# Two-layer encoder trunk: latent and neighbourhood attention, squared-ReLU MLP, final RMSNorm

A Trainium2 kernel in Tile, and a series of changes to it. Each change is traced through the code, then its result is given.

The kernel keeps the residual stream in two `[P, 2048]` tiles `xt` and runs two layers over it, streaming every weight panel through `raw` tiles that the scalar and vector engines split into a high and a low `F32R` part. `gemm_a` and `gemm_b` accumulate those parts in PSUM for most of the projections and `w_ff1`; `gemm_s` handles `w_out` and `w_ff2` with a 2x2 block product that uses Strassen steps at the indices in `SPAIRS` and gathers its results in up to eight banks `b`. Attention heads, transposes and norms are Python generators held in `pending` and `queued`; `tick()`, `have()` and `drain()` decide where in the instruction stream their next step is emitted. Activations live in 44 shared `slots` buffers and PSUM in eight buffers of tag `bank`; each layer opens `wpool` and `tmp` for its first half and `wpool2` and `tmp2` for its second. Tracked dependences between tile accesses order the engines and DMAs, and a tile waits for a slot until the accessors of an earlier holder have finished.

## The reference

~~~python
import jax, jax.numpy as jnp
from jax import lax
import numpy as np
D_MODEL = 2048
BATCH = 1
SEQ = 256
DEPTH = 2
GRID_W = 64
MLA_HEADS = 8
Q_LORA = 512
KV_LORA = 512
QK_NOPE = 128
QK_ROPE = 64
V_HEAD = 128
ROPE_THETA = 10000.0
Q_BLOCK = 128
NA_HEADS = 8
NA_HEAD_DIM = 128
NA_KH = 8
NA_KW = 16
D_FF = 4 * D_MODEL
EPS = 1e-6
MLA_W = MLA_HEADS * V_HEAD
NA_W = NA_HEADS * NA_HEAD_DIM
IN_WIDTHS = (Q_LORA, KV_LORA, QK_ROPE, NA_W, NA_W, NA_W, D_MODEL, D_MODEL)
IN_SPLITS = tuple(int(v) for v in np.cumsum(IN_WIDTHS)[:-1])
IN_TOTAL = int(sum(IN_WIDTHS))
kernel_name = "hybrid_mla_natten_sqrelu_encoder"
def rmsnorm(x, g):
    xf = x.astype(jnp.float32)
    y = xf * lax.rsqrt(jnp.mean(xf * xf, axis=-1, keepdims=True) + EPS)
    return (y * g.astype(jnp.float32)).astype(x.dtype)
def rope(x, cos, sin):
    x1, x2 = jnp.split(x, 2, axis=-1)
    return jnp.concatenate([x1 * cos - x2 * sin, x2 * cos + x1 * sin], axis=-1)
def mla_attention(q_nope, q_pe, k_nope, k_pe, v):
    B, S, H, _ = q_nope.shape
    nblk = S // Q_BLOCK
    scale = (QK_NOPE + QK_ROPE) ** -0.5
    qn_b = q_nope.reshape(B, nblk, Q_BLOCK, H, QK_NOPE).transpose(1, 0, 2, 3, 4)
    qp_b = q_pe.reshape(B, nblk, Q_BLOCK, H, QK_ROPE).transpose(1, 0, 2, 3, 4)
    def block(args):
        qn, qp = args
        s = (jnp.einsum('bqhd,bkhd->bhqk', qn, k_nope)
             + jnp.einsum('bqhd,bkd->bhqk', qp, k_pe)).astype(jnp.float32) * scale
        p = jax.nn.softmax(s, axis=-1).astype(v.dtype)
        return jnp.einsum('bhqk,bkhd->bqhd', p, v)
    out = lax.map(block, (qn_b, qp_b))
    return out.transpose(1, 0, 2, 3, 4).reshape(B, S, H * V_HEAD)
def neighbourhood_attention(q, k, v, rpb):
    B, S, H, d = q.shape
    rows = S // GRID_W
    kh = min(NA_KH, rows)
    r = jnp.arange(rows)
    row_start = jnp.clip(r - kh // 2, 0, rows - kh)
    row_idx = row_start[:, None] + jnp.arange(kh)[None, :]
    c = jnp.arange(GRID_W)
    col_start = jnp.clip(c - NA_KW // 2, 0, GRID_W - NA_KW)
    col_ok = (c[None, :] >= col_start[:, None]) & (c[None, :] < col_start[:, None] + NA_KW)
    qg = q.reshape(B, rows, GRID_W, H, d)
    kg = k.reshape(B, rows, GRID_W, H, d)[:, row_idx]
    vg = v.reshape(B, rows, GRID_W, H, d)[:, row_idx]
    s = jnp.einsum('brqhd,brikhd->brhqik', qg, kg).astype(jnp.float32) * (d ** -0.5)
    dy = row_idx - r[:, None] + (NA_KH - 1)
    dx = jnp.clip(c[None, :] - c[:, None], -(NA_KW - 1), NA_KW - 1) + (NA_KW - 1)
    bias = rpb.astype(jnp.float32)[:, dy][..., dx]
    bias = bias.transpose(1, 0, 3, 2, 4)
    s = jnp.where(col_ok[:, None, :], s + bias[None], -jnp.inf)
    p = jax.nn.softmax(s.reshape(B, rows, H, GRID_W, kh * GRID_W), axis=-1)
    p = p.reshape(B, rows, H, GRID_W, kh, GRID_W).astype(v.dtype)
    out = jnp.einsum('brhqik,brikhd->brqhd', p, vg)
    return out.reshape(B, S, H * d)
def setup_inputs(seed: int = 0) -> dict:
    key = jax.random.key(seed)
    ks = jax.random.split(key, 16)
    f32 = jnp.float32
    def w(k, shape, fan_in):
        return jax.random.normal(k, shape, f32) * fan_in ** -0.5
    def gain(k, shape):
        return 1.0 + 0.01 * jax.random.normal(k, shape, f32)
    return {
        "x": jax.random.normal(ks[0], (BATCH, SEQ, D_MODEL), f32),
        "norm_mix": gain(ks[1], (DEPTH, D_MODEL)),
        "w_in": w(ks[2], (DEPTH, D_MODEL, IN_TOTAL), D_MODEL),
        "norm_qa": gain(ks[3], (DEPTH, Q_LORA)),
        "w_uq": w(ks[4], (DEPTH, Q_LORA, MLA_HEADS * (QK_NOPE + QK_ROPE)), Q_LORA),
        "norm_kva": gain(ks[5], (DEPTH, KV_LORA)),
        "w_ukv": w(ks[6], (DEPTH, KV_LORA, MLA_HEADS * (QK_NOPE + V_HEAD)), KV_LORA),
        "rpb": 0.02 * jax.random.normal(ks[7], (DEPTH, NA_HEADS, 2 * NA_KH - 1, 2 * NA_KW - 1), f32),
        "w_o_mla": w(ks[8], (DEPTH, MLA_W, D_MODEL), MLA_W),
        "w_o_na": w(ks[9], (DEPTH, NA_W, D_MODEL), NA_W),
        "w_out": w(ks[10], (DEPTH, D_MODEL, D_MODEL), D_MODEL),
        "norm_mlp": gain(ks[11], (DEPTH, D_MODEL)),
        "w_ff1": w(ks[12], (DEPTH, D_MODEL, D_FF), D_MODEL),
        "w_ff2": w(ks[13], (DEPTH, D_FF, D_MODEL), D_FF),
        "norm_final": gain(ks[14], (D_MODEL,)),
    }
def reference(x, norm_mix, w_in, norm_qa, w_uq, norm_kva, w_ukv, rpb, w_o_mla, w_o_na,
              w_out, norm_mlp, w_ff1, w_ff2, norm_final):
    B, S, _ = x.shape
    pos = jnp.arange(S, dtype=jnp.float32)
    inv_freq = 1.0 / (ROPE_THETA ** (jnp.arange(0, QK_ROPE, 2, dtype=jnp.float32) / QK_ROPE))
    ang = pos[:, None] * inv_freq[None, :]
    cos = jnp.cos(ang).astype(x.dtype)
    sin = jnp.sin(ang).astype(x.dtype)
    for l in range(DEPTH):
        u = rmsnorm(x, norm_mix[l])
        proj = u @ w_in[l]
        c_q, c_kv, k_pe, q_na, k_na, v_na, gate_a, gate_b = jnp.split(proj, IN_SPLITS, axis=-1)
        q = (rmsnorm(c_q, norm_qa[l]) @ w_uq[l]).reshape(B, S, MLA_HEADS, QK_NOPE + QK_ROPE)
        kv = (rmsnorm(c_kv, norm_kva[l]) @ w_ukv[l]).reshape(B, S, MLA_HEADS, QK_NOPE + V_HEAD)
        q_nope, q_pe = q[..., :QK_NOPE], q[..., QK_NOPE:]
        k_nope, v = kv[..., :QK_NOPE], kv[..., QK_NOPE:]
        q_pe = rope(q_pe, cos[:, None, :], sin[:, None, :])
        k_pe = rope(k_pe, cos, sin)
        y_a = mla_attention(q_nope, q_pe, k_nope, k_pe, v) @ w_o_mla[l]
        hs = (B, S, NA_HEADS, NA_HEAD_DIM)
        y_b = neighbourhood_attention(q_na.reshape(hs), k_na.reshape(hs), v_na.reshape(hs), rpb[l]) @ w_o_na[l]
        merged = jax.nn.sigmoid(gate_a) * y_a + jax.nn.sigmoid(gate_b) * y_b
        x = x + merged @ w_out[l]
        h = rmsnorm(x, norm_mlp[l]) @ w_ff1[l]
        x = x + jnp.square(jax.nn.relu(h)) @ w_ff2[l]
    return rmsnorm(x, norm_final)
_drawn_inputs = setup_inputs
def setup_inputs(seed=0):
    import zlib
    import numpy as np
    out = dict(_drawn_inputs(seed))
    spreads = {}
    factors = {'norm_mix': 8.0,
     'norm_qa': 8.0,
     'norm_kva': 8.0,
     'rpb': 8.0,
     'norm_mlp': 4.886,
     'norm_final': 5.589}
    for name, (base, spread) in spreads.items():
        noise = np.random.default_rng([zlib.crc32(name.encode()), seed]).standard_normal(out[name].shape)
        drawn = base * np.exp(spread * noise) if base else spread * noise
        out[name] = __import__('jax').numpy.asarray(drawn.astype(out[name].dtype))
    for name, factor in factors.items():
        out[name] = (out[name] * factor).astype(out[name].dtype)
    return out
~~~

## The kernel

This version passes the check below.

~~~python
from contextlib import ExitStack
import concourse.bass as bass
import concourse.tile as tile
from concourse import mybir
from concourse.masks import make_identity
from concourse._compat import with_exitstack
F32 = mybir.dt.float32
F32R = mybir.dt.float32r
AF = mybir.ActivationFunctionType
ALU = mybir.AluOpType
AX = mybir.AxisListType
P = 128
S = 256
D = 2048
DEPTH = 2
LORA = 512
HEADS = 8
NOPE, ROPE, VD = 128, 64, 128
GRID_W = 64
NA_KH, NA_KW = 8, 16
EPS = 1e-6
NEG = -1.0e30
RPB_W = 2 * NA_KW - 1
NC = D // P
C_Q, C_KV, C_KPE, C_QN, C_KN, C_VN, C_GA, C_GB = 0, 512, 1024, 1088, 2112, 3136, 4160, 6208
MLA_SCALE = float((NOPE + ROPE) ** -0.5)
NA_SCALE = float(128 ** -0.5)
G_MIX, G_MLP, G_QA, G_KVA, G_ALL = 0, 2 * NC, 4 * NC, 4 * NC + 8, 4 * NC + 16
NSLOT, SMALL, RBUFS, HBUFS = 44, 8, 3, 4
SPAIRS = (2, 4, 6)
SPACING, LAG1, LAG2 = 6, 13, 3
@with_exitstack
def trunk(ctx: ExitStack, tc: tile.TileContext, x, w_in, w_uq, w_ukv, rpb, w_o_mla, w_o_na,
          w_out, w_ff1, w_ff2, gains, gain_fin, cos, sin, turns, halves, mask, out):
    nc = tc.nc
    const = ctx.enter_context(tc.tile_pool(name="const", bufs=1))
    slots = ctx.enter_context(tc.tile_pool(name="slots", bufs=NSLOT))
    keep = ctx.enter_context(tc.tile_pool(name="keep", bufs=2))
    psum = ctx.enter_context(tc.tile_pool(name="psum", bufs=8, space=bass.MemoryType.PSUM))
    tmp = wpool = None
    hbufs, smalls = HBUFS, SMALL
    def bank():
        return psum.tile([P, 512], F32, tag="bank", name="bank", bufs=8)
    abank = bank
    def pair():
        return slots.tile([P, 512], F32R, tag="slot", name="pair")
    def wide():
        return slots.tile([P, 512], F32, tag="slot", name="wide")
    def small():
        return tmp.tile([P, S], F32, tag="small", name="small", bufs=smalls)
    ident = const.tile([P, P], F32, name="ident")
    make_identity(nc, ident)
    ones = const.tile([P, P], F32, name="ones")
    nc.gpsimd.memset(ones, 1.0)
    mhalf = const.tile([P, 2], F32, name="mhalf")
    nc.gpsimd.memset(mhalf, -0.5)
    g_sb = const.tile([P, G_ALL], F32, name="g_sb")
    nc.scalar.dma_start(g_sb, gains)
    cos_sb = const.tile([P, S], F32, name="cos_sb")
    nc.gpsimd.dma_start(cos_sb, cos)
    sin_sb = const.tile([P, S], F32, name="sin_sb")
    nc.gpsimd.dma_start(sin_sb, sin)
    turn = const.tile([P, P], F32, name="turn")
    nc.gpsimd.dma_start(turn, turns)
    half = const.tile([P, 2], F32, name="half")
    nc.gpsimd.dma_start(half, halves)
    mask_sb = const.tile([P, GRID_W], F32, name="mask_sb")
    nc.gpsimd.dma_start(mask_sb, mask)
    xt = [const.tile([P, D], F32, name=f"xt{t}") for t in range(2)]
    pending, queued, clock = [], [], [0, -100]
    def tick():
        clock[0] += 1
        for i, (ready, gen) in enumerate(pending):
            if ready <= clock[0]:
                advance(i)
                return
        if queued and clock[0] - clock[1] >= SPACING:
            clock[1] = clock[0]
            pending.append((clock[0], queued.pop(0)))
            advance(len(pending) - 1)
    def advance(i):
        gen = pending[i][1]
        lag = next(gen, None)
        if lag is None:
            pending.pop(i)
        else:
            pending[i] = (clock[0] + lag, gen)
    def drain():
        while pending or queued:
            if pending:
                clock[0] = max(clock[0], pending[0][0])
            tick()
    def start(gen, lag):
        pending.append((clock[0] + lag, gen))
    def have(acts, k):
        while acts[k] is None:
            advance(min(range(len(pending)), key=lambda i: pending[i][0]))
        return acts[k]
    def split(dst, src, scale=1.0):
        nc.scalar.activation(dst[:, :S], src, AF.Copy, scale=scale)
        if isinstance(scale, float) and scale == 1.0:
            nc.vector.tensor_tensor(dst[:, S:], src, dst[:, :S].bitcast(F32), op=ALU.subtract)
        else:
            nc.vector.scalar_tensor_tensor(dst[:, S:], src, scale, dst[:, :S].bitcast(F32),
                                           op0=ALU.mult, op1=ALU.subtract)
    def weights(w, nk, c0, n, before=None):
        step = 2 if before else 4
        for k0 in range(0, nk, 2):
            if before:
                before(k0)
            if k0 % step == 0:
                raw = wpool.tile([P, 2048], F32, tag="raw", name="raw", bufs=RBUFS)
                raw = raw[:, :step * n].rearrange("p (k n) -> p k n", n=n)
                nc.sync.dma_start(raw, w[k0 * P:(k0 + step) * P, c0:c0 + n].rearrange("(k p) n -> p k n", p=P))
            if hbufs == 3:
                if k0 % 4 == 0:
                    his = wpool.tile([P, 2048], F32R, tag="hi", name="hi", bufs=hbufs)
                    los = wpool.tile([P, 2048], F32R, tag="lo", name="lo", bufs=hbufs)
                    his, los = (t[:, :4 * n].rearrange("p (k n) -> p k n", n=n) for t in (his, los))
                    nc.scalar.copy(his, raw)
                    nc.vector.tensor_tensor(los, raw, his.bitcast(F32), op=ALU.subtract)
                yield k0, his[:, k0 % 4:k0 % 4 + 2], los[:, k0 % 4:k0 % 4 + 2]
                continue
            hi = wpool.tile([P, 1024], F32R, tag="hi", name="hi", bufs=hbufs)
            lo = wpool.tile([P, 1024], F32R, tag="lo", name="lo", bufs=hbufs)
            hi, lo = (t[:, :2 * n].rearrange("p (k n) -> p k n", n=n) for t in (hi, lo))
            src = raw[:, k0 % step:k0 % step + 2]
            nc.scalar.copy(hi, src)
            nc.vector.tensor_tensor(lo, src, hi.bitcast(F32), op=ALU.subtract)
            yield k0, hi, lo
    def weights_twice(w, nk, c0, n):
        raw = wpool.tile([P, 2048], F32, tag="raw", name="raw", bufs=RBUFS)
        raw = raw[:, :nk * n].rearrange("p (k n) -> p k n", n=n)
        nc.sync.dma_start(raw, w[:nk * P, c0:c0 + n].rearrange("(k p) n -> p k n", p=P))
        for k0 in range(0, nk, 8):
            hi = wpool.tile([P, 1024], F32R, tag="hi", name="hi", bufs=hbufs)
            lo = wpool.tile([P, 1024], F32R, tag="lo", name="lo", bufs=hbufs)
            hi, lo = (t.rearrange("p (k e n) -> p k e n", e=2, n=n) for t in (hi, lo))
            src = raw[:, k0:k0 + 8]
            for e in range(2):
                nc.scalar.copy(hi[:, :, e], src)
                nc.vector.tensor_tensor(lo[:, :, e], src, hi[:, :, e].bitcast(F32), op=ALU.subtract)
            hi, lo = (t.rearrange("p k e n -> p k (e n)") for t in (hi, lo))
            yield k0, hi, lo
    def mm_b(ps, wh, wl, a, first, last):
        nc.tensor.matmul(ps, wh, a, start=first, stop=False)
        nc.tensor.matmul(ps[:, :S], wl, a[:, :S], start=False, stop=last)
    def mm_a(ps, a, t, wh, wl, first, last):
        nc.tensor.matmul(ps, a[:, t * P:(t + 1) * P], wh, start=first, stop=False)
        nc.tensor.matmul(ps, a[:, t * P:(t + 1) * P], wl, start=False, stop=False)
        nc.tensor.matmul(ps, a[:, S + t * P:S + (t + 1) * P], wh, start=False, stop=last)
    def mm_3(ps, ah, al, bh, bl, first, last):
        nc.tensor.matmul(ps, ah, bh, start=first, stop=False)
        nc.tensor.matmul(ps, ah, bl, start=False, stop=False)
        nc.tensor.matmul(ps, al, bh, start=False, stop=last)
    def whole(ps):
        h = small()
        nc.scalar.copy(h, ps[:, S:])
        t = small()
        nc.vector.tensor_tensor(t, ps[:, :S], h, op=ALU.add)
        return t
    def gemm_a(w, c0, acts, evac):
        nk = len(acts)
        ps = [bank() for _ in range(2)]
        for k0, wh, wl in weights(w, nk, c0, 512):
            for t in range(2):
                for k in range(k0, k0 + 2):
                    mm_a(ps[t], have(acts, k), t, wh[:, k - k0], wl[:, k - k0], k == 0, k == nk - 1)
                tick()
        for t in range(2):
            evac(t, ps[t])
    def gemm_b(w, c0, acts, evac, before=None, ahead=None):
        nk = len(acts)
        ps = [bank() for _ in range(4)]
        for k0, wh, wl in weights(w, nk, c0, 512, before):
            for m in range(4):
                ms = slice(m * P, (m + 1) * P)
                for k in range(2):
                    mm_b(ps[m], wh[:, k, ms], wl[:, k, ms], have(acts, k0 + k), k0 + k == 0, k0 + k == nk - 1)
                tick()
        if ahead:
            ahead()
        for m in range(4):
            evac(m, ps[m])
    def rows_of(col):
        dg = [keep.tile([P, P], F32, tag="diag", name="diag", bufs=4) for _ in range(2)]
        for t in range(2):
            nc.vector.tensor_scalar_mul(dg[t], ident, col[:, t:t + 1])
        yield 5
        pb = abank()
        for t in range(2):
            nc.tensor.matmul(pb[:, t * P:(t + 1) * P], ones, dg[t], start=True, stop=True)
        row = keep.tile([P, S], F32, tag="rrow", name="rrow", bufs=4)
        nc.vector.tensor_copy(row, pb[:, :S])
        return row
    def root(v, width, name):
        nc.vector.tensor_scalar(v, v, 1.0 / width, EPS, op0=ALU.mult, op1=ALU.add)
        col = keep.tile([P, 2], F32, tag="rcol", name=name, bufs=6)
        nc.gpsimd.tensor_tensor(col, v, mhalf, op=ALU.pow)
        return col
    class Norm:
        def __init__(self, width):
            self.width, self.acc = width, None
        def add(self, t):
            if self.acc is None:
                self.acc = tmp.tile([P, S], F32, tag="acc", name="acc", bufs=2)
                nc.scalar.activation(self.acc, t, AF.Square)
                return
            sq = small()
            nc.scalar.activation(sq, t, AF.Square)
            nc.vector.tensor_tensor(self.acc, self.acc, sq, op=ALU.add)
        def scales(self):
            ps = abank()
            for t in range(2):
                nc.tensor.matmul(ps[:, 2 * t:2 * t + 2], self.acc[:, t * P:(t + 1) * P], ones[:, :2],
                                 start=True, stop=True)
            v = keep.tile([P, 2], F32, tag="var", name="var", bufs=2)
            nc.vector.tensor_copy(v, ps[:, 0:4:2])
            self.col = root(v, self.width, "col")
            self.row = yield from rows_of(self.col)
    class RowNorm:
        def __init__(self):
            self.sums = keep.tile([P, 2, 4], F32, tag="sums", name="sums", bufs=2)
        def add(self, t, c4):
            junk = keep.tile([P, 512], F32, tag="junk", name="junk", bufs=1)
            nc.scalar.activation(junk, xt[t][:, c4 * 512:(c4 + 1) * 512], AF.Square,
                                 accum_out=self.sums[:, t, c4:c4 + 1])
        def scale(self):
            v = keep.tile([P, 2], F32, tag="var", name="var", bufs=2)
            nc.vector.tensor_reduce(v, self.sums, axis=AX.X, op=ALU.add)
            self.col = root(v, D, "col")
        def scales(self):
            self.scale()
            self.half = keep.tile([P, 2], F32, tag="rcol", name="half", bufs=6)
            nc.vector.tensor_scalar_mul(self.half, self.col, 0.5)
            self.row = yield from rows_of(self.col)
    def operand(f, strassen):
        a11, a21, a12, a22, s1, s2, s3, s4 = (f[:, i] for i in range(8))
        if strassen:
            nc.vector.tensor_tensor(s1, a21, a22, op=ALU.add)
            nc.vector.tensor_tensor(s2, s1, a11, op=ALU.subtract)
            nc.vector.tensor_tensor(s4, a12, s2, op=ALU.subtract)
            nc.vector.tensor_tensor(s3, a21, a11, op=ALU.subtract)
        hi, lo = [], []
        for i in range(0, 8 if strassen else 4, 4):
            src = f[:, i:i + 4].rearrange("p a q -> p (a q)")
            h, lw = pair(), pair()
            nc.scalar.copy(h, src)
            nc.vector.tensor_tensor(lw, src, h.bitcast(F32), op=ALU.subtract)
            hi += [h[:, i * P:(i + 1) * P] for i in range(4)]
            lo += [lw[:, i * P:(i + 1) * P] for i in range(4)]
        return hi, lo
    def turned_pair(src, c, dst, j):
        tp = abank()
        for i in range(2):
            for t in range(2):
                nc.tensor.transpose(tp[:, (2 * i + t) * P:(2 * i + t + 1) * P],
                                    src(t)[:, (2 * c + i) * P:(2 * c + i + 1) * P], ident)
        f = tmp.tile([P, 8, P], F32, tag="f", name="f", bufs=2)
        nc.scalar.activation(f[:, :4].rearrange("p a q -> p (a q)"), tp, AF.Copy, scale=0.5)
        dst[j] = operand(f, j in SPAIRS)
        return
        yield
    def gemm_s(w, c0, acts, evac):
        n = len(acts)
        b = {}
        count = {}
        total = {i: 0 for i in range(1, 9)}
        for j in range(n):
            for i in (range(1, 8) if j in SPAIRS else (2, 3, 4, 4 + 4)):
                total[i] += 3 if j in SPAIRS else 6
        def mm3(i, ah, al, wh, wl):
            if i not in b:
                b[i], count[i] = bank(), 0
            for x, y in ((ah, wh), (ah, wl), (al, wh)):
                count[i] += 1
                nc.tensor.matmul(b[i], x, y, start=count[i] == 1, stop=count[i] == total[i])
        def parts(src):
            hi = wpool.tile([P, 2048], F32R, tag="hi", name="hi", bufs=3)[:, :src.shape[-1]]
            lo = wpool.tile([P, 2048], F32R, tag="lo", name="lo", bufs=3)[:, :src.shape[-1]]
            nc.scalar.copy(hi, src)
            nc.vector.tensor_tensor(lo, src, hi.bitcast(F32), op=ALU.subtract)
            return [(hi[:, i:i + 512], lo[:, i:i + 512]) for i in range(0, src.shape[-1], 512)]
        for j in range(n):
            raw = wpool.tile([P, 2048], F32, tag="raw", name="raw", bufs=RBUFS)
            nc.sync.dma_start(raw.rearrange("p (k n) -> p k n", n=1024),
                              w[2 * j * P:(2 * j + 2) * P, c0:c0 + 1024].rearrange("(k p) n -> p k n", p=P))
            if j not in SPAIRS:
                ws = parts(raw)
                for k in range(2):
                    left, right = ws[2 * k:2 * k + 2]
                    ah, al = have(acts, j)
                    for i, t, side in ((2, 0, right), (3, 0, left), (4, 1, right), (8, 1, left)):
                        mm3(i, ah[2 * k + t], al[2 * k + t], *side)
                        if t:
                            tick()
                continue
            if j == SPAIRS[0]:
                drain()
            b12, b11, b22, b21 = (raw[:, i:i + 512] for i in range(0, 2048, 512))
            ts = wpool.tile([P, 4, 512], F32, tag="t", name="t", bufs=2)
            t1, t3, t2, t4 = (ts[:, i] for i in range(4))
            nc.vector.tensor_tensor(ts[:, :2], b12.rearrange("p (a n) -> p a n", a=1).to_broadcast([P, 2, 512]),
                                    raw[:, 512:1536].rearrange("p (a n) -> p a n", a=2), op=ALU.subtract)
            nc.vector.tensor_tensor(t2, b22, t1, op=ALU.subtract)
            nc.vector.tensor_tensor(t4, b21, t2, op=ALU.subtract)
            w11, w22, w21 = parts(raw[:, 512:])
            w1, w3, w2, w4 = parts(ts.rearrange("p a n -> p (a n)"))
            (a11, _, a12, a22, s1, s2, s3, s4), low = have(acts, j)
            (l11, _, l12, l22, r1, r2, r3, r4) = low
            mm3(1, a11, l11, *w11)
            mm3(2, a12, l12, *w21)
            tick()
            mm3(3, s4, r4, *w22)
            mm3(5, s1, r1, *w1)
            tick()
            mm3(7, s3, r3, *w3)
            mm3(6, s2, r2, *w2)
            tick()
            mm3(4, a22, l22, *w4)
        evac(b)
    def turned(src, c4, dst, scale):
        for c in range(0, 4, 2):
            tp = abank()
            for i in range(2):
                for t in range(2):
                    nc.tensor.transpose(tp[:, (2 * i + t) * P:(2 * i + t + 1) * P],
                                        src(t)[:, (c + i) * P:(c + i + 1) * P], ident)
            for i in range(2):
                a = pair()
                split(a, tp[:, i * S:(i + 1) * S], scale(4 * c4 + c + i))
                dst[4 * c4 + c + i] = a
            yield 1
    def turned_x(c4, dst, g0):
        return turned(lambda t: xt[t][:, c4 * 512:(c4 + 1) * 512], c4, dst, lambda c: g_sb[:, g0 + c:g0 + c + 1])
    def normed(norm, src, g):
        a = pair()
        split(a, src, g_sb[:, g:g + 1])
        norm.add(src)
        return a
    def rope(t, put):
        pr = abank()[:, :S]
        nc.tensor.matmul(pr, turn, t, start=True, stop=True)
        u = small()
        nc.vector.tensor_tensor(u, pr, sin_sb, op=ALU.mult)
        nc.vector.tensor_tensor(t, t, cos_sb, op=ALU.mult)
        nc.vector.tensor_tensor(t, t, u, op=ALU.add)
        put(t)
        return
        yield
    def softmax_pv(s, scale, vt, j, put):
        nmx = tmp.tile([P, 2], F32, tag="nmx", name="nmx", bufs=4)
        nc.vector.tensor_reduce(nmx, s, axis=AX.X, op=ALU.max, negate=True)
        if scale != 1.0:
            nms = tmp.tile([P, 2], F32, tag="nmx", name="nms", bufs=4)
            nc.vector.tensor_scalar_mul(nms, nmx, scale)
            nmx = nms
        p = tmp.tile([P, 2, S], F32, tag="sp", name="p", bufs=3)
        sm = tmp.tile([P, 2], F32, tag="sm", name="sm", bufs=4)
        for b in range(2):
            nc.scalar.activation(p[:, b], s[:, b], AF.Exp, bias=nmx[:, b:b + 1], scale=scale,
                                 accum_out=sm[:, b:b + 1])
        inv = tmp.tile([P, 2], F32, tag="inv", name="inv", bufs=4)
        nc.vector.reciprocal(inv, sm)
        for b in range(2):
            nc.vector.tensor_scalar_mul(p[:, b], p[:, b], inv[:, b:b + 1])
        yield LAG1
        pt = abank().rearrange("p (k q) -> p k q", k=2)
        for k in range(2):
            for b in range(2):
                nc.tensor.transpose(pt[:, k, b * P:(b + 1) * P], p[:, b, k * P:(k + 1) * P], ident)
        pp = tmp.tile([P, 2, 512], F32R, tag="pp", name="pp", bufs=2)
        nc.scalar.copy(pp[:, :, :S], pt)
        nc.vector.tensor_tensor(pp[:, :, S:], pt, pp[:, :, :S].bitcast(F32), op=ALU.subtract)
        yield LAG2
        po = abank()[:, :S]
        js = slice(j * P, (j + 1) * P)
        for k in range(2):
            mm_3(po, vt[k][0][:, js], vt[k][1][:, js], pp[:, k, :S], pp[:, k, S:], k == 0, k == 1)
        o = pair()
        split(o, po)
        put(o)
    def values(ps, col, t):
        vh = slots.tile([P, 512], F32R, tag="slot", name="vh")
        vl = slots.tile([P, 512], F32R, tag="slot", name="vl")
        nc.scalar.activation(vh, ps, AF.Copy, scale=col[:, t:t + 1])
        nc.vector.scalar_tensor_tensor(vl, ps, col[:, t:t + 1], vh.bitcast(F32),
                                       op0=ALU.mult, op1=ALU.subtract)
        return vh, vl
    def to_pair(norm, dst):
        def evac(m, ps):
            t = whole(ps)
            nc.vector.tensor_tensor(t, t, norm.row, op=ALU.mult)
            dst[m] = pair()
            split(dst[m], t)
        return evac
    def na_head(l, h, q, k, vt, put):
        mb = tmp.tile([P, 6, GRID_W], F32, tag="mb", name="mb", bufs=2)
        for e in range(2):
            src = rpb[l, h, 5 - e]
            nc.gpsimd.dma_start(
                mb[e * 64:(e + 1) * 64],
                bass.AP(tensor=src.tensor, offset=src.offset + 15,
                        ap=[[RPB_W - 1, GRID_W], [GRID_W * RPB_W, 6], [1, GRID_W]]))
        nc.gpsimd.tensor_tensor(mb, mb, mask_sb.rearrange("p (o k) -> p o k", o=1).to_broadcast(
            [P, 6, GRID_W]), op=ALU.add)
        ps_s = abank().rearrange("p (b k) -> p b k", b=2)
        for b in range(2):
            mm_3(ps_s[:, b], q[:, b * P:(b + 1) * P], q[:, S + b * P:S + (b + 1) * P],
                 k[:, :S], k[:, S:], True, True)
        s = tmp.tile([P, 2, S], F32, tag="sp", name="s", bufs=3)
        for b in range(2):
            nc.vector.scalar_tensor_tensor(
                s[:, b], ps_s[:, b], NA_SCALE, mb[:, 2 - 2 * b:6 - 2 * b].rearrange("p i k -> p (i k)"),
                op0=ALU.mult, op1=ALU.add)
        yield from softmax_pv(s, 1.0, vt, h % 4, put)
    def mla_head(h, qn, qr, kn, ke, vt, put):
        ps_s = abank().rearrange("p (b k) -> p b k", b=2)
        for b in range(2):
            bs, ls = slice(b * P, (b + 1) * P), slice(S + b * P, S + (b + 1) * P)
            mm_3(ps_s[:, b], qn[:, bs], qn[:, ls], kn[:, :S], kn[:, S:], True, False)
            mm_3(ps_s[:, b], qr[0][:, bs], qr[0][:, ls], ke[:, :S], ke[:, S:], False, True)
        yield from softmax_pv(ps_s, MLA_SCALE, vt, h % 2, put)
    def key_pe(ke):
        def put(t):
            for e in range(2):
                ke[e] = pair()
                split(ke[e], t, half[:, e:e + 1])
        return put
    def query_pe(qr):
        def put(t):
            qr[0] = pair()
            split(qr[0], t)
        return put
    def setter(dst, h):
        def put(o):
            dst[h] = o
        return put
    norm = RowNorm()
    xg = [None] * NC
    def load(c4):
        for t in range(2):
            queue = nc.sync if c4 == 0 else nc.scalar
            queue.dma_start(xt[t][:, c4 * 512:(c4 + 1) * 512], x[t * P:(t + 1) * P, c4 * 512:(c4 + 1) * 512])
    def enter(k0):
        if k0 == 0:
            load(0)
        if 2 <= k0 <= 6:
            load(k0 // 2)
        if k0 % 4 == 0:
            enter.gen = turned_x(k0 // 4, xg, G_MIX)
            for t in range(2):
                norm.add(t, k0 // 4)
        next(enter.gen)
    for l in range(DEPTH):
        half_a = ExitStack()
        hbufs, smalls = HBUFS, SMALL
        wpool = half_a.enter_context(tc.tile_pool(name="wpool", bufs=4, reuse_waits="tile"))
        tmp = half_a.enter_context(tc.tile_pool(name="tmp", bufs=2, reuse_waits="tile"))
        wi = w_in[l]
        mix = norm
        def scaled(mix=mix, first=l == 0):
            if first:
                start(mix.scales(), 0)
            if not hasattr(mix, "row"):
                drain()
        att_na, ke = [None] * HEADS, [None] * 2
        for g in range(2):
            qn, kn = [None] * 4, [None] * 4
            gemm_b(wi, C_QN + g * 512, xg, to_pair(mix, qn), enter if l == g == 0 else None,
                   scaled if g == 0 else None)
            gemm_b(wi, C_KN + g * 512, xg, to_pair(mix, kn))
            ps = [bank() for _ in range(2)]
            for k0, wh, wl in weights(wi, NC, C_VN + g * 512, 512):
                for t in range(2):
                    for k in range(k0, k0 + 2):
                        mm_a(ps[t], xg[k], t, wh[:, k - k0], wl[:, k - k0], k == 0, k == NC - 1)
                    tick()
                    tick()
            vt = [values(ps[t], mix.col, t) for t in range(2)]
            for j in range(4):
                h = g * 4 + j
                queued.append(na_head(l, h, qn[j], kn[j], vt, setter(att_na, h)))
        nq, nkv = Norm(LORA), Norm(LORA)
        cq, ckv = [None] * 4, [None] * 4
        def latent(dst, n, g0):
            def evac(m, ps):
                t = whole(ps)
                nc.vector.tensor_tensor(t, t, mix.row, op=ALU.mult)
                dst[m] = normed(n, t, g0 + m)
            return evac
        gemm_b(wi, C_Q, xg, latent(cq, nq, G_QA + 4 * l))
        start(nq.scales(), 10)
        gemm_b(wi, C_KV, xg, latent(ckv, nkv, G_KVA + 4 * l))
        start(nkv.scales(), 10)
        ps = bank()
        for k0, wh, wl in weights_twice(wi, NC, C_KPE, ROPE):
            for k in range(8):
                mm_b(ps, wh[:, k], wl[:, k], xg[k0 + k], k0 + k == 0, k0 + k == NC - 1)
        t = whole(ps)
        nc.vector.tensor_tensor(t, t, mix.row, op=ALU.mult)
        start(rope(t, key_pe(ke)), 4)
        part = {}
        def gate(th):
            def evac(t, ps):
                th[t] = tmp.tile([P, 512], F32, tag="th", name="th", bufs=4)
                nc.scalar.activation(th[t], ps, AF.Tanh, scale=mix.half[:, t:t + 1])
            return evac
        for c4 in range(4):
            th = [None] * 2
            def merge(t, ps):
                part[t, c4] = wide()
                nc.vector.scalar_tensor_tensor(part[t, c4], th[t], 1.0, ps, op0=ALU.add, op1=ALU.mult)
            gemm_a(wi, C_GB + c4 * 512, xg, gate(th))
            if c4 == 0:
                drain()
            gemm_a(w_o_na[l], c4 * 512, att_na, merge)
        att = [None] * HEADS
        for g in range(4):
            qn, kn, qr = [None] * 2, [None] * 2, [None]
            wk = [(wh[:, k], wl[:, k]) for _, wh, wl in weights(w_uq[l], 4, g * 384, 384) for k in range(2)]
            ps = bank()
            for k in range(4):
                mm_b(ps, wk[k][0][:, 2 * NOPE:], wk[k][1][:, 2 * NOPE:], cq[k], k == 0, k == 3)
            tick()
            t = whole(ps)
            nc.vector.tensor_tensor(t, t, nq.row, op=ALU.mult)
            start(rope(t, query_pe(qr)), 3)
            for m in range(2):
                ps = bank()
                ms = slice(m * NOPE, (m + 1) * NOPE)
                for k in range(4):
                    mm_b(ps, wk[k][0][:, ms], wk[k][1][:, ms], cq[k], k == 0, k == 3)
                    if k % 2:
                        tick()
                to_pair(nq, qn)(m, ps)
            wk = [(wh[:, k], wl[:, k]) for _, wh, wl in weights(w_ukv[l], 4, g * 512, 512) for k in range(2)]
            for m in range(2):
                ps = bank()
                ms = slice(m * 256, m * 256 + NOPE)
                for k in range(4):
                    mm_b(ps, wk[k][0][:, ms], wk[k][1][:, ms], ckv[k], k == 0, k == 3)
                    if k % 2:
                        tick()
                to_pair(nkv, kn)(m, ps)
            vv = lambda w: w.rearrange("p (h x) -> p h x", x=NOPE + VD)[:, :, NOPE:]
            vt = []
            for t in range(2):
                ps = bank()[:, :2 * VD]
                for k in range(4):
                    mm_a(ps, ckv[k], t, vv(wk[k][0]), vv(wk[k][1]), k == 0, k == 3)
                    if k % 2:
                        tick()
                v = pair()
                split(v, ps, nkv.col[:, t:t + 1])
                vt.append((v[:, :S], v[:, S:]))
            for j in range(2):
                h = g * 2 + j
                queued.append(mla_head(h, qn[j], qr, kn[j], ke[j], vt, setter(att, h)))
        mg = [None] * (NC // 2)
        for c4 in range(4):
            th = [None] * 2
            def merge(t, ps):
                m = part[t, c4]
                nc.vector.scalar_tensor_tensor(th[t], th[t], 1.0, ps, op0=ALU.add, op1=ALU.mult)
                nc.vector.tensor_tensor(m, m, th[t], op=ALU.add)
            gemm_a(wi, C_GA + c4 * 512, xg, gate(th))
            if c4 == 0:
                drain()
            gemm_a(w_o_mla[l], c4 * 512, att, merge)
        drain()
        half_a.close()
        last = l == DEPTH - 1
        half_b = ExitStack()
        hbufs, smalls = 3, 3
        wpool = half_b.enter_context(tc.tile_pool(name="wpool2", bufs=4, reuse_waits="tile"))
        tmp = half_b.enter_context(tc.tile_pool(name="tmp2", bufs=2, reuse_waits="tile"))
        for c4 in range(4):
            for c in range(2):
                start(turned_pair(lambda t, c4=c4: part[t, c4], c, mg, 2 * c4 + c), 0)
        def residual(g, n=None, then=None):
            def put(x, u):
                nc.vector.tensor_tensor(x, x, u, op=ALU.add)
            def evac(b):
                x11, x12, x21, x22 = (xt[t][:, g * 1024 + 512 * side:g * 1024 + 512 * side + 512]
                                      for t, side in ((0, 1), (0, 0), (1, 1), (1, 0)))
                p1, u2, u3, u4 = (wide() for _ in range(4))
                nc.scalar.copy(p1, b[1])
                nc.vector.tensor_tensor(u2, p1, b[6], op=ALU.add)
                put(x11, p1)
                nc.vector.tensor_tensor(u4, u2, b[5], op=ALU.add)
                put(x12, u4)
                nc.vector.tensor_tensor(u3, u2, b[7], op=ALU.add)
                put(x21, u3)
                nc.vector.tensor_tensor(x22, x22, b[5], op=ALU.add)
                put(x22, u3)
                nc.vector.tensor_tensor(x12, x12, b[3], op=ALU.add)
                nc.vector.tensor_tensor(x11, x11, b[2], op=ALU.add)
                nc.vector.tensor_tensor(x22, x22, b[8], op=ALU.add)
                nc.vector.tensor_tensor(x21, x21, b[4], op=ALU.add)
                for c4 in (2 * g, 2 * g + 1):
                    for t in range(2):
                        if n is not None:
                            n.add(t, c4)
                    if then is not None:
                        start(then(c4), 4)
            return evac
        mlp = RowNorm()
        xg = [None] * NC
        for g in range(2):
            gemm_s(w_out[l], g * 1024, mg,
                   residual(g, mlp, lambda c4, xg=xg: turned_x(c4, xg, G_MLP + l * NC)))
        def scaled_mlp():
            start(mlp.scales(), 0)
            while not hasattr(mlp, "row"):
                advance(len(pending) - 1)
        norm = RowNorm()
        nxt = [None] * NC
        NB = 4
        for b in range(NB):
            hid = [None] * (NC // 2)
            def relu2(m, ps, c4):
                if m % 2 == 0:
                    relu2.f = tmp.tile([P, 8, P], F32, tag="f", name="f", bufs=2)
                h = small()
                nc.scalar.copy(h, ps[:, S:])
                t = small()
                nc.vector.tensor_tensor(t, ps[:, :S], h, op=ALU.add)
                nc.vector.scalar_tensor_tensor(t, t, 0.0, mlp.row, op0=ALU.max, op1=ALU.mult)
                nc.scalar.activation(relu2.f[:, 2 * (m % 2):2 * (m % 2) + 2].rearrange("p a q -> p (a q)"), t, AF.Square)
                if m % 2:
                    j = 2 * c4 + m // 2
                    hid[j] = operand(relu2.f, j in SPAIRS)
            for c4 in range(4):
                gemm_b(w_ff1[l], b * D + c4 * 512, xg, lambda m, ps, c4=c4: relu2(m, ps, c4),
                       None, scaled_mlp if b == c4 == 0 else None)
            if last and b == NB - 1:
                gfin = [wide() for _ in range(4)]
                for c4 in range(4):
                    nc.gpsimd.dma_start(gfin[c4], gain_fin[:, c4 * 512:(c4 + 1) * 512].to_broadcast([P, 512]))
            for g in range(2):
                if b < NB - 1:
                    ev = residual(g)
                elif last:
                    ev = residual(g, norm)
                else:
                    ev = residual(g, norm, lambda c4, nxt=nxt: turned_x(c4, nxt, G_MIX + (l + 1) * NC))
                gemm_s(w_ff2[l][b * D:(b + 1) * D, :], g * 1024, hid, ev)
        xg = nxt
        if not last:
            start(norm.scales(), 10)
            while pending:
                drain()
        half_b.close()
    drain()
    norm.scale()
    for c4 in range(4):
        for t in range(2):
            cs = slice(c4 * 512, (c4 + 1) * 512)
            o = wide()
            nc.vector.scalar_tensor_tensor(o, xt[t][:, cs], norm.col[:, t:t + 1], gfin[c4],
                                           op0=ALU.mult, op1=ALU.mult)
            nc.sync.dma_start(out[t * P:(t + 1) * P, cs], o)
def _constants():
    import numpy as np
    inv = np.float32(1.0) / np.power(10000.0, np.arange(0, ROPE, 2) / ROPE).astype(np.float32)
    ang = (np.arange(S, dtype=np.float32)[:, None] * inv[None, :]).astype(np.float64)
    cos, sin = np.cos(ang).T, np.sin(ang).T
    cos = np.tile(cos, (4, 1)).astype(np.float32)
    sin = np.tile(np.concatenate([-sin, sin]), (2, 1)).astype(np.float32)
    p = np.arange(P)
    turns = (p[:, None] == (p ^ 32)[None, :]).astype(np.float32)
    halves = np.stack([p < 64, p >= 64], axis=1).astype(np.float32)
    c = np.arange(GRID_W)
    start = np.clip(c - NA_KW // 2, 0, GRID_W - NA_KW)[:, None]
    ok = (c[None, :] >= start) & (c[None, :] < start + NA_KW)
    mask = np.where(ok, 0.0, NEG).astype(np.float32)
    return {"cos": cos, "sin": sin, "turns": turns, "halves": halves, "mask": np.concatenate([mask, mask])}
def kernel(x, norm_mix, w_in, norm_qa, w_uq, norm_kva, w_ukv, rpb, w_o_mla, w_o_na, w_out,
           norm_mlp, w_ff1, w_ff2, norm_final):
    import numpy as np
    import concourse.bacc as bacc
    from concourse.bass_utils import run_bass_kernel_spmd
    cols = lambda a: np.asarray(a).reshape(-1, P).T
    gains = np.ascontiguousarray(np.concatenate(
        [cols(a) for a in (norm_mix, norm_mlp, norm_qa, norm_kva)], axis=1))
    rpb = np.asarray(rpb)
    rpb = np.broadcast_to(rpb[:, :, :, None, :], rpb.shape[:3] + (GRID_W, RPB_W))
    ins = {
        "x": np.ascontiguousarray(np.asarray(x).reshape(S, D)), "w_in": w_in, "w_uq": w_uq,
        "w_ukv": w_ukv, "rpb": rpb, "w_o_mla": w_o_mla, "w_o_na": w_o_na, "w_out": w_out,
        "w_ff1": w_ff1, "w_ff2": w_ff2, "gains": gains,
        "gain_fin": np.asarray(norm_final).reshape(1, D), **_constants(),
    }
    w_uq = np.asarray(w_uq).reshape(DEPTH, LORA, HEADS // 2, 2, NOPE + ROPE)
    ins["w_uq"] = np.concatenate([w_uq[..., :NOPE].reshape(DEPTH, LORA, HEADS // 2, 2 * NOPE),
                                  w_uq[..., NOPE:].reshape(DEPTH, LORA, HEADS // 2, 2 * ROPE)],
                                 axis=-1).reshape(DEPTH, LORA, HEADS * (NOPE + ROPE))
    nc = bacc.Bacc("TRN2", target_bir_lowering=False, num_devices=1, dynamic_dma_scratch_size=8192)
    arrays, args = {}, []
    for name, a in ins.items():
        a = np.ascontiguousarray(a)
        arrays[f"in_{name}"] = a
        args.append(nc.dram_tensor(f"in_{name}", a.shape, mybir.dt.from_np(a.dtype), kind="ExternalInput").ap())
    args.append(nc.dram_tensor("out_0", (S, D), F32, kind="ExternalOutput").ap())
    with tile.TileContext(nc, schedule_with_timeline_sim=True) as tc:
        trunk(tc, *args)
    r = run_bass_kernel_spmd(nc, [arrays], core_ids=[0])
    return np.asarray(r.results[0]["out_0"]).reshape(1, S, D)
~~~

## The check

Each version is built for the chip and then run in the instruction-level simulator with its race detector on. The run must end, and the outputs must be finite and agree with the reference within bounds. A version can fail by a data race (a PSUM bank conflict among them), a semaphore race, a deadlock, NaN or inf, wrong values, a read of memory that it has not written, or a refusal by the build. The simulator fills memory that was never written with NaN and refuses most reads of bytes that still belong to an earlier tile. Tile gives a tile its slot at its first write; tiles of one tag take their slots in the order in which the code first writes them, while other ready work may be reordered; a deadlock over slots is found when the kernel is built.

## Change 1, to the kernel above

~~~diff
--- before.py
+++ after.py
@@ -112,15 +112,6 @@
                 raw = wpool.tile([P, 2048], F32, tag="raw", name="raw", bufs=RBUFS)
                 raw = raw[:, :step * n].rearrange("p (k n) -> p k n", n=n)
                 nc.sync.dma_start(raw, w[k0 * P:(k0 + step) * P, c0:c0 + n].rearrange("(k p) n -> p k n", p=P))
-            if hbufs == 3:
-                if k0 % 4 == 0:
-                    his = wpool.tile([P, 2048], F32R, tag="hi", name="hi", bufs=hbufs)
-                    los = wpool.tile([P, 2048], F32R, tag="lo", name="lo", bufs=hbufs)
-                    his, los = (t[:, :4 * n].rearrange("p (k n) -> p k n", n=n) for t in (his, los))
-                    nc.scalar.copy(his, raw)
-                    nc.vector.tensor_tensor(los, raw, his.bitcast(F32), op=ALU.subtract)
-                yield k0, his[:, k0 % 4:k0 % 4 + 2], los[:, k0 % 4:k0 % 4 + 2]
-                continue
             hi = wpool.tile([P, 1024], F32R, tag="hi", name="hi", bufs=hbufs)
             lo = wpool.tile([P, 1024], F32R, tag="lo", name="lo", bufs=hbufs)
             hi, lo = (t[:, :2 * n].rearrange("p (k n) -> p k n", n=n) for t in (hi, lo))
~~~

The change deletes the branch of `weights` taken when `hbufs == 3`, so `gemm_b` on `w_ff1` now splits each `raw` tile into two `[P, 1024]` `hi` and `lo` pairs. Two things are to be checked: whether both halves of `raw` are split before its slot is reused, and whether the narrower tiles share the three slots of tags `hi` and `lo` with those of `parts` without a deadlock.

In the second half of a layer `hbufs` is 3, and only `gemm_b` on `w_ff1` calls `weights`, with `before` as `None`, so `step` is 4. A `raw` of `[P, 4, 512]` is loaded when `k0 % 4 == 0`. At that step `src` is `raw[:, 0:2]`; at the next the name `raw` is still bound and `src` is `raw[:, 2:4]`. Two scalar copies and two vector subtractions read the tile, and its slot is released after all four. The load that reuses the slot comes later in the code. Each element gets the same two parts, and `wh[:, k, ms]` with `k` 0 or 1 names the same rows.

Tags `hi` and `lo` have `bufs=3` in both users and are sized by the 8 KiB tiles of `parts`, so `wpool2` does not grow. The generator resumes only after the 16 matmuls on its pair are emitted, and a Strassen step keeps two tiles per tag live. A tile waiting for a slot therefore waits on readers that precede it. Those need `ps` and `xg`, whose generators write no `hi` or `lo`, so no circle forms.

Verdict: it passes the check.

Result: the version passed the check.

## Change 2, to the kernel above

~~~diff
--- before.py
+++ after.py
@@ -295,8 +295,6 @@
                         if t:
                             tick()
                 continue
-            if j == SPAIRS[0]:
-                drain()
             b12, b11, b22, b21 = (raw[:, i:i + 512] for i in range(0, 2048, 512))
             ts = wpool.tile([P, 4, 512], F32, tag="t", name="t", bufs=2)
             t1, t3, t2, t4 = (ts[:, i] for i in range(4))
@@ -580,24 +578,27 @@
                 start(turned_pair(lambda t, c4=c4: part[t, c4], c, mg, 2 * c4 + c), 0)
         def residual(g, n=None, then=None):
             def put(x, u):
-                nc.vector.tensor_tensor(x, x, u, op=ALU.add)
+                if n is None:
+                    nc.gpsimd.dma_start(x, u, accum_op=ALU.add)
+                else:
+                    nc.vector.tensor_tensor(x, x, u, op=ALU.add)
             def evac(b):
                 x11, x12, x21, x22 = (xt[t][:, g * 1024 + 512 * side:g * 1024 + 512 * side + 512]
                                       for t, side in ((0, 1), (0, 0), (1, 1), (1, 0)))
                 p1, u2, u3, u4 = (wide() for _ in range(4))
                 nc.scalar.copy(p1, b[1])
+                nc.vector.tensor_tensor(x11, x11, b[2], op=ALU.add)
+                put(x11, p1)
+                nc.vector.tensor_tensor(x12, x12, b[3], op=ALU.add)
+                nc.vector.tensor_tensor(x22, x22, b[8], op=ALU.add)
+                nc.vector.tensor_tensor(x22, x22, b[5], op=ALU.add)
                 nc.vector.tensor_tensor(u2, p1, b[6], op=ALU.add)
-                put(x11, p1)
                 nc.vector.tensor_tensor(u4, u2, b[5], op=ALU.add)
+                nc.vector.tensor_tensor(u3, u2, b[7], op=ALU.add)
                 put(x12, u4)
-                nc.vector.tensor_tensor(u3, u2, b[7], op=ALU.add)
+                nc.vector.tensor_tensor(x21, x21, b[4], op=ALU.add)
+                put(x22, u3)
                 put(x21, u3)
-                nc.vector.tensor_tensor(x22, x22, b[5], op=ALU.add)
-                put(x22, u3)
-                nc.vector.tensor_tensor(x12, x12, b[3], op=ALU.add)
-                nc.vector.tensor_tensor(x11, x11, b[2], op=ALU.add)
-                nc.vector.tensor_tensor(x22, x22, b[8], op=ALU.add)
-                nc.vector.tensor_tensor(x21, x21, b[4], op=ALU.add)
                 for c4 in (2 * g, 2 * g + 1):
                     for t in range(2):
                         if n is not None:
~~~

The change removes the `drain()` before the first Strassen step of `gemm_s`, reorders the adds in `evac`, and makes `put` an accumulating DMA when `n is None`. Two things are to be checked: whether every pending generator has taken its last `abank()` before `b` holds all eight banks, and whether each accumulating DMA into `xt` is ordered against every other access of the same columns.

With `SPAIRS` at 2, 4, 6, steps 0 and 1 use only banks 2, 3, 4 and 8 and make four `tick()` calls each, eight in all. In `w_out` with `g` = 0, `have(acts, j)` runs the first of eight one-step `turned_pair` generators and seven ticks run the rest. With `g` = 1, and likewise in a non-final layer's last `w_ff2` block, two `turned_x` generators start with lag 4. They take banks at ticks 4 and 5, then 7 and 8; tick 6 ends the first. Only the second's closing step, which takes no bank, is left at `j` = 2. Other `w_ff2` calls have nothing pending, and `queued` is empty. Every `abank()` thus precedes bank 1.

`n is None` holds for `w_ff2` blocks 0 to 2. In `evac` each of `x11`, `x12`, `x21`, `x22` is a distinct 512-column block, gets its vector adds first and exactly one DMA as its last access. The Trainium skill's DMA page requires a completion wait around an accumulating DMA and puts accumulation on GpSimd. `nc.gpsimd` issues it, and the tracked write-after-write dependences supply the waits after its own block's vector adds and before the next block's. The summed terms are unchanged.

Verdict: it passes the check.

Result: the version passed the check.

## Change 3, to the kernel above

~~~diff
--- before.py
+++ after.py
@@ -208,7 +208,7 @@
                 return
             sq = small()
             nc.scalar.activation(sq, t, AF.Square)
-            nc.vector.tensor_tensor(self.acc, self.acc, sq, op=ALU.add)
+            nc.gpsimd.tensor_tensor(self.acc, self.acc, sq, op=ALU.add)
         def scales(self):
             ps = abank()
             for t in range(2):
@@ -237,10 +237,10 @@
     def operand(f, strassen):
         a11, a21, a12, a22, s1, s2, s3, s4 = (f[:, i] for i in range(8))
         if strassen:
-            nc.vector.tensor_tensor(s1, a21, a22, op=ALU.add)
-            nc.vector.tensor_tensor(s2, s1, a11, op=ALU.subtract)
-            nc.vector.tensor_tensor(s4, a12, s2, op=ALU.subtract)
-            nc.vector.tensor_tensor(s3, a21, a11, op=ALU.subtract)
+            nc.gpsimd.tensor_tensor(s1, a21, a22, op=ALU.add)
+            nc.gpsimd.tensor_tensor(s2, s1, a11, op=ALU.subtract)
+            nc.gpsimd.tensor_tensor(s4, a12, s2, op=ALU.subtract)
+            nc.gpsimd.tensor_tensor(s3, a21, a11, op=ALU.subtract)
         hi, lo = [], []
         for i in range(0, 8 if strassen else 4, 4):
             src = f[:, i:i + 4].rearrange("p a q -> p (a q)")
~~~

The change moves the accumulation into `self.acc` in `Norm.add` and the four Strassen sums in `operand` from the vector engine to GpSimd. Two things are to be checked: whether `self.acc`, `sq` and every slice of `f` lie in SBUF and never in PSUM, and whether the sums `s1` to `s4` are complete before the scalar and vector engines split `f[:, 4:8]`.

`self.acc` and `sq` are tiles of `tmp`, an SBUF pool, and both are written by `nc.scalar.activation`. `f` is also a `tmp` tile: in `turned_pair` the scalar engine copies the bank `tp` into `f[:, :4]`, and in `relu2` it squares an SBUF `t` into `relu2.f`. PSUM is read by the scalar and vector engines only, so all operands of the moved instructions are in SBUF. That meets the rule of the Trainium skill's GPSIMD page that this engine has no PSUM access.

In `operand`, `s1` to `s4` are `f[:, 4]` to `f[:, 7]`. `s2` reads `s1` and `s4` reads `s2`, each on the same partitions, so every core reads back only its own 16. The copy and the subtraction on `f[:, 4:8]` follow all four writes in the code and run on other engines; the tracked read-after-write dependence makes them wait for completion. The matmuls in `scales` wait in the same way for the three GpSimd additions into `self.acc`. No tile or tag is added, and each moved instruction needs only tiles written before it, so no slot wait closes on itself.

Verdict: it passes the check.

Result: the version passed the check.

## Change 4, on top of change 2

~~~diff
--- before.py
+++ after.py
@@ -27,7 +27,7 @@
 NA_SCALE = float(128 ** -0.5)
 G_MIX, G_MLP, G_QA, G_KVA, G_ALL = 0, 2 * NC, 4 * NC, 4 * NC + 8, 4 * NC + 16
 NSLOT, SMALL, RBUFS, HBUFS = 44, 8, 3, 4
-SPAIRS = (2, 4, 6)
+SPAIRS = (0, 3, 6)
 SPACING, LAG1, LAG2 = 6, 13, 3
 @with_exitstack
 def trunk(ctx: ExitStack, tc: tile.TileContext, x, w_in, w_uq, w_ukv, rpb, w_o_mla, w_o_na,
~~~

The change sets `SPAIRS` to `(0, 3, 6)`, so `gemm_s`, which has no `drain()` here, takes its first Strassen step at `j` = 0. Two things are to be checked: whether every `abank()` of the pending `turned_pair` and `turned_x` generators comes before `b` holds all eight banks, and whether `total` and `count` still give each bank one `start` and one `stop`.

The first `gemm_s` is `w_out` with eight `turned_pair` generators pending, one for each `mg[j]`. At `j` = 0, `have(acts, j)` runs generator 0, and the Strassen step opens banks 1, 2, 3, 5, 7, 6 and 4, while its three ticks run generators 1, 2 and 3. `b` then holds seven banks. At `j` = 1 the first tick runs generator 4 in the one free bank, `mm3(8, ...)` opens the eighth, and the next tick emits generator 5, whose transposes into `tp` need a ninth.

A bank of `b` is freed only by the reads in `evac`, after its last matmul. Banks 2, 3, 4 and 8 still need the products of `j` = 5 with `mg[5]`, which generator 5 has to write. Banks 1, 5, 6 and 7 need `j` = 6 and thus `mg[6]`, whose bank is requested after generator 5's. Three `hi` slots fill with the parts for `j` = 5 and 6, and the split for `j` = 7 waits too.

`total` stays consistent: 9 for banks 1, 5, 6, 7, 39 for 2, 3, 4 and 30 for 8, equal to the matmuls that `mm3` emits into each bank. The circle over the eight banks has no exit.

Verdict: it deadlocks.

Result: the version deadlocked.

~~~text
DeadlockException: Deadlock detected!
Tile bank_4990 (needed by I-4991, InstMatmult from kernel.py::257) is waiting for a slot of tag 'bank' (without tag= or offset=, a tile's tag is its name) of pool 'psum' (bufs=8); all of that tag's slots are held by bank_4891, bank_4895, bank_4910, bank_4914, bank_4929, bank_4933, bank_4956, bank_4986.
Tile raw_5364 (needed by I-5365, InstDMACopy from kernel.py::286) is waiting for a slot of tag 'raw' (without tag= or offset=, a tile's tag is its name) of pool 'wpool2' (bufs=3); all of that tag's slots are held by raw_5203, raw_5258, raw_5300.
Tile hi_5205 (needed by I-5207, InstTensorCopy from kernel.py::281) is waiting for a slot of tag 'hi' (without tag= or offset=, a tile's tag is its name) of pool 'wpool2' (bufs=3); all of that tag's slots are held by hi_5140, hi_5174, hi_5178.
[cut]
~~~

## Change 5, on top of change 2

~~~diff
--- before.py
+++ after.py
@@ -585,7 +585,7 @@
             def evac(b):
                 x11, x12, x21, x22 = (xt[t][:, g * 1024 + 512 * side:g * 1024 + 512 * side + 512]
                                       for t, side in ((0, 1), (0, 0), (1, 1), (1, 0)))
-                p1, u2, u3, u4 = (wide() for _ in range(4))
+                p1, u2, u3, u4 = (tmp.tile([P, 512], F32, tag="u", name="u", bufs=4) for _ in range(4))
                 nc.scalar.copy(p1, b[1])
                 nc.vector.tensor_tensor(x11, x11, b[2], op=ALU.add)
                 put(x11, p1)
~~~

The change takes `p1`, `u2`, `u3` and `u4` in `evac` from a new four-buffer tag `u` of `tmp` instead of from `slots`. Two things are to be checked: whether `tmp2` with four more `[P, 512]` buffers fits in SBUF beside `const`, `slots`, `keep` and `wpool2`, and whether each `u` slot is rewritten only after the accumulating DMAs that read it have completed.

`tmp2` is entered after `const`, `slots`, `keep` and `wpool2`, when the first half's pools are closed. Per partition, `slots` takes 44 x 2048 = 90,112 bytes. `wpool2` takes 90,112 as well: three `raw`, three `hi`, three `lo` and two `t` of 8192 each. `const` holds 16,384 for `xt` and about 4,176 more; `keep` holds 8,192 in `diag`, `rrow` and `junk` plus small columns. The sum is about 209,100 bytes.

The Trainium skill's SBUF page gives 224 KiB, 229,376 bytes, per partition on trn2, less the DMA descriptor scratch, here `dynamic_dma_scratch_size=8192`. At most about 12,080 bytes remain. In the version it starts from, `tmp2` holds two `f` of 4096 and three `small` of 1024, 11,264 bytes, which fits. Tag `u` adds 4 x 2048 = 8,192, and 19,456 does not fit.

Reuse of `u` is ordered. Each accumulating DMA is a tracked reader of its tile, the next `evac` writes a slot only after those readers, and the DMAs depend on nothing later. The space for `tmp2`, however, is missing whatever the order of those accesses.

Verdict: the build refuses it.

Result: the version was refused by the build.

~~~text
ValueError: Not enough space for pool "tmp2" with 19 kb per partition, max_allocated=0 in MemoryType.SB. There was 11.40625 kb per partition left
  Pool allocated at kernel.py:575
  line 708, in kernel: trunk(tc, *args)
~~~

## Change 6, on top of change 2

~~~diff
--- before.py
+++ after.py
@@ -295,6 +295,8 @@
                         if t:
                             tick()
                 continue
+            if j == SPAIRS[0]:
+                drain()
             b12, b11, b22, b21 = (raw[:, i:i + 512] for i in range(0, 2048, 512))
             ts = wpool.tile([P, 4, 512], F32, tag="t", name="t", bufs=2)
             t1, t3, t2, t4 = (ts[:, i] for i in range(4))
@@ -585,7 +587,7 @@
             def evac(b):
                 x11, x12, x21, x22 = (xt[t][:, g * 1024 + 512 * side:g * 1024 + 512 * side + 512]
                                       for t, side in ((0, 1), (0, 0), (1, 1), (1, 0)))
-                p1, u2, u3, u4 = (wide() for _ in range(4))
+                p1, u2, u3, u4 = (tmp.tile([P, 512], F32, tag="u", name="u", bufs=4) for _ in range(4))
                 nc.scalar.copy(p1, b[1])
                 nc.vector.tensor_tensor(x11, x11, b[2], op=ALU.add)
                 put(x11, p1)
~~~

The change restores the `drain()` before the first Strassen step of `gemm_s` and takes the four temporaries of `evac` from a new tag `u` of `tmp`. Two things are to be checked: whether the restored `drain()` finishes all pending `abank()` users before `b` fills PSUM, and whether the four `u` buffers fit in SBUF with `slots`, `wpool2` and the rest of `tmp2`.

`SPAIRS[0]` is 2, so when `drain()` runs, `b` holds banks 2, 3, 4 and 8, and four are free for `tp`. `drain()` loops until `pending` and `queued` are empty, and nothing in `gemm_s` starts a generator after it until `evac` has read `b`. Banks 1, 5, 7 and 6 are opened only after that line, so no `abank()` comes between the filling of `b` and its reads in `evac`. The first place holds.

In the second half `tmp` is `tmp2`, with tags `f` (2 x 4 KiB), `small` (3 x 1 KiB, since `smalls` is 3) and now `u` (4 x 2 KiB), in total 19 KiB per partition. Open beside it are `slots` with 44 x 2 KiB = 88 KiB, `wpool2` with eleven 8 KiB buffers (`raw` 3, `hi` 3, `lo` 3, `t` 2) = 88 KiB, `const` with about 20 KiB, of which `xt` is 16, and `keep` with about 8 KiB. That is just over 204 KiB.

A partition has 224 KiB, and `dynamic_dma_scratch_size=8192` reserves 8 of them, which leaves 216. Less than 12 KiB is left when `tmp2` is entered: the 11 KiB of `f` and `small` fit there, but with `u` the pool cannot be placed.

Verdict: the build refuses it.

Result: the version was refused by the build.

~~~text
ValueError: Not enough space for pool "tmp2" with 19 kb per partition, max_allocated=0 in MemoryType.SB. There was 11.40625 kb per partition left
  Pool allocated at kernel.py:577
  line 710, in kernel: trunk(tc, *args)
~~~

## Change 7, on top of change 2

~~~diff
--- before.py
+++ after.py
@@ -27,7 +27,7 @@
 NA_SCALE = float(128 ** -0.5)
 G_MIX, G_MLP, G_QA, G_KVA, G_ALL = 0, 2 * NC, 4 * NC, 4 * NC + 8, 4 * NC + 16
 NSLOT, SMALL, RBUFS, HBUFS = 44, 8, 3, 4
-SPAIRS = (2, 4, 6)
+SPAIRS = (0, 3, 6)
 SPACING, LAG1, LAG2 = 6, 13, 3
 @with_exitstack
 def trunk(ctx: ExitStack, tc: tile.TileContext, x, w_in, w_uq, w_ukv, rpb, w_o_mla, w_o_na,
@@ -295,6 +295,8 @@
                         if t:
                             tick()
                 continue
+            if j == SPAIRS[0]:
+                drain()
             b12, b11, b22, b21 = (raw[:, i:i + 512] for i in range(0, 2048, 512))
             ts = wpool.tile([P, 4, 512], F32, tag="t", name="t", bufs=2)
             t1, t3, t2, t4 = (ts[:, i] for i in range(4))
~~~

The change sets `SPAIRS` to `(0, 3, 6)` and restores the `drain()` in `gemm_s` at `j == SPAIRS[0]`, which is now the first step. Two things are to be checked: whether no generator that needs `abank()` remains pending once `b` holds all eight banks, and whether the operands that `drain()` builds at once fit in the 44 buffers of `slots` along with what is still live.

`j == SPAIRS[0]` is true at `j` = 0, and `drain()` stands before the first `mm3`, when this call's `b` is empty. It loops until `pending` and `queued` are empty, and `gemm_s` starts no generator before `evac`, so later ticks emit nothing. Step 0 then opens banks 1, 2, 3, 5, 7, 6 and 4, and `mm3(8, ...)` at `j` = 1 the eighth. For `g` = 1 the drained `turned_x` steps use banks that the previous `evac` frees, and those reads need only matmuls already emitted.

`operand` takes two `slots` buffers for a plain index and four for one in `SPAIRS`, so eight operands take 5 x 2 + 3 x 4 = 22. In `w_out` with `g` = 0 the eight `part` tiles are also live, 30 in all. With `g` = 1 there are 22 for `mg`, 8 for the new `xg` and 4 temporaries, 34. The `w_ff2` blocks reach 22 + 16 + 4 = 42 with `xg`. All stay within 44. `turned_pair`, `relu2` and `gemm_s` test the same `SPAIRS`, so eight-part operands meet Strassen steps, and `total` equals the emitted matmuls in each bank.

Verdict: it passes the check.

Result: the version passed the check.
